# Vector-engine schedule of the feed-forward layer where plain products hand over to Strassen quads: taps, combines, weight splits and gated products of the second trip

A Trainium2 kernel in raw Bass, reviewed for correctness before it was run.

## The reference

~~~python
import jax, jax.numpy as jnp
from jax import lax
import numpy as np
D_MODEL = 1024
BATCH = 1
SEQ = 1024
DEPTH = 2
N_A_LAYERS = DEPTH // 2
N_B_LAYERS = DEPTH - N_A_LAYERS
CHUNK = 128
SGU_WIDTH = D_MODEL
SGU_GROUPS = 8
SGU_GROUP_DIM = SGU_WIDTH // SGU_GROUPS
HEAD_DIM = 64
N_Q_HEADS = D_MODEL // HEAD_DIM
N_KV_HEADS = 4
Q_PER_KV = N_Q_HEADS // N_KV_HEADS
WINDOW = 128
BLOCK = WINDOW
D_FF = ((8 * D_MODEL // 3 + 255) // 256) * 256
CONV_WIDTH = 3
EPS = 1e-6
kernel_name = "yoco_gmlp_swa_sink_convffn"
def rms_norm(x, g):
    xf = x.astype(jnp.float32)
    y = xf * lax.rsqrt(jnp.mean(xf * xf, axis=-1, keepdims=True) + EPS)
    return (y * g.astype(jnp.float32)).astype(x.dtype)
def alibi_slopes(n_heads):
    h = jnp.arange(1, n_heads + 1, dtype=jnp.float32)
    return jnp.exp2(-8.0 * h / n_heads)
def causal_depthwise_conv(h, w, b):
    c = h.shape[-1]
    y = lax.conv_general_dilated(
        h, w[:, None, :].astype(h.dtype), window_strides=(1,),
        padding=[(CONV_WIDTH - 1, 0)], dimension_numbers=("NWC", "WIO", "NWC"),
        feature_group_count=c)
    return y + b.astype(h.dtype)
def conv_ffn(x, g_norm, w_in, conv_w, conv_b, w_out):
    h = rms_norm(x, g_norm)
    hu = causal_depthwise_conv(h @ w_in, conv_w, conv_b)
    gate, up = jnp.split(hu, 2, axis=-1)
    return (jax.nn.silu(gate) * up) @ w_out
def chunked_sgu(x, g_norm, w_in, g_v, w_s, b_s, w_out):
    b, s, _ = x.shape
    nc = s // CHUNK
    h = rms_norm(x, g_norm)
    z = jax.nn.gelu(h @ w_in, approximate=False)
    u, v = jnp.split(z, 2, axis=-1)
    v = rms_norm(v, g_v).reshape(b, nc, CHUNK, SGU_GROUPS, SGU_GROUP_DIM)
    tril = jnp.tril(jnp.ones((CHUNK, CHUNK), dtype=bool))
    w_causal = jnp.where(tril[None], w_s, 0).astype(v.dtype)
    sv = jnp.einsum("gts,bnsgc->bntgc", w_causal, v) + b_s.T.astype(v.dtype)[None, None, :, :, None]
    y = u.reshape(b, nc, CHUNK, SGU_GROUPS, SGU_GROUP_DIM) * sv
    return y.reshape(b, s, SGU_WIDTH) @ w_out
def to_band(t):
    b, s, hk, hd = t.shape
    blk = t.reshape(b, s // BLOCK, BLOCK, hk, hd)
    prev = jnp.pad(blk[:, :-1], ((0, 0), (1, 0), (0, 0), (0, 0), (0, 0)))
    return jnp.concatenate([prev, blk], axis=2)
def shared_kv(x, g_kv, w_kv, g_k):
    b, s, _ = x.shape
    kv = rms_norm(x, g_kv) @ w_kv
    k, v = jnp.split(kv, 2, axis=-1)
    k = rms_norm(k.reshape(b, s, N_KV_HEADS, HEAD_DIM), g_k)
    v = v.reshape(b, s, N_KV_HEADS, HEAD_DIM)
    return to_band(k), to_band(v)
def swa_sink_attention(x, k_band, v_band, g_norm, w_q, g_q, sinks, w_o):
    b, s, _ = x.shape
    nb = s // BLOCK
    q = (rms_norm(x, g_norm) @ w_q).reshape(b, s, N_Q_HEADS, HEAD_DIM)
    q = rms_norm(q, g_q).reshape(b, nb, BLOCK, N_KV_HEADS, Q_PER_KV, HEAD_DIM)
    logits = jnp.einsum("bntkgd,bnskd->bnkgts", q, k_band).astype(jnp.float32)
    logits = logits * (HEAD_DIM ** -0.5)
    t_idx = jnp.arange(BLOCK)[:, None]
    j_idx = jnp.arange(2 * BLOCK)[None, :]
    dist = t_idx + BLOCK - j_idx
    in_window = (dist >= 0) & (dist < WINDOW)
    first_blk = (jnp.arange(nb) == 0)[:, None, None] & (j_idx < BLOCK)[None]
    mask = in_window[None] & ~first_blk
    slopes = alibi_slopes(N_Q_HEADS).reshape(N_KV_HEADS, Q_PER_KV)
    bias = -slopes[:, :, None, None] * dist.astype(jnp.float32)[None, None]
    logits = jnp.where(mask[None, :, None, None], logits + bias[None, None], -jnp.inf)
    sink = sinks.astype(jnp.float32).reshape(N_KV_HEADS, Q_PER_KV)[None, None, :, :, None, None]
    m = jnp.maximum(jnp.max(logits, axis=-1, keepdims=True), sink)
    p = jnp.exp(logits - m)
    denom = jnp.sum(p, axis=-1, keepdims=True) + jnp.exp(sink - m)
    p = (p / denom).astype(v_band.dtype)
    o = jnp.einsum("bnkgts,bnskd->bntkgd", p, v_band).reshape(b, s, N_Q_HEADS * HEAD_DIM)
    return o @ w_o
def setup_inputs(seed: int = 0) -> dict:
    key = jax.random.key(seed)
    ks = jax.random.split(key, 20)
    def nrm(k, shape, scale):
        return jax.random.normal(k, shape, jnp.float32) * scale
    def gain(k, shape):
        return 1.0 + 0.1 * jax.random.normal(k, shape, jnp.float32)
    qd = N_Q_HEADS * HEAD_DIM
    return {
        "x": nrm(ks[0], (BATCH, SEQ, D_MODEL), 1.0),
        "a_norm": gain(ks[1], (N_A_LAYERS, D_MODEL)),
        "a_w_in": nrm(ks[2], (N_A_LAYERS, D_MODEL, 2 * SGU_WIDTH), D_MODEL ** -0.5),
        "a_v_norm": gain(ks[3], (N_A_LAYERS, SGU_WIDTH)),
        "a_w_s": nrm(ks[4], (N_A_LAYERS, SGU_GROUPS, CHUNK, CHUNK), CHUNK ** -0.5),
        "a_b_s": gain(ks[5], (N_A_LAYERS, SGU_GROUPS, CHUNK)),
        "a_w_out": nrm(ks[6], (N_A_LAYERS, SGU_WIDTH, D_MODEL), SGU_WIDTH ** -0.5),
        "f_norm": gain(ks[7], (DEPTH, D_MODEL)),
        "f_w_in": nrm(ks[8], (DEPTH, D_MODEL, 2 * D_FF), D_MODEL ** -0.5),
        "f_conv_w": nrm(ks[9], (DEPTH, CONV_WIDTH, 2 * D_FF), CONV_WIDTH ** -0.5),
        "f_conv_b": nrm(ks[10], (DEPTH, 2 * D_FF), 0.02),
        "f_w_out": nrm(ks[11], (DEPTH, D_FF, D_MODEL), D_FF ** -0.5),
        "kv_norm": gain(ks[12], (D_MODEL,)),
        "w_kv": nrm(ks[13], (D_MODEL, 2 * N_KV_HEADS * HEAD_DIM), D_MODEL ** -0.5),
        "k_norm": gain(ks[14], (HEAD_DIM,)),
        "b_norm": gain(ks[15], (N_B_LAYERS, D_MODEL)),
        "b_w_q": nrm(ks[16], (N_B_LAYERS, D_MODEL, qd), D_MODEL ** -0.5),
        "b_q_norm": gain(ks[17], (N_B_LAYERS, HEAD_DIM)),
        "b_sinks": nrm(ks[18], (N_B_LAYERS, N_Q_HEADS), 1.0),
        "b_w_o": nrm(ks[19], (N_B_LAYERS, qd, D_MODEL), qd ** -0.5),
    }
def reference(x, a_norm, a_w_in, a_v_norm, a_w_s, a_b_s, a_w_out,
              f_norm, f_w_in, f_conv_w, f_conv_b, f_w_out,
              kv_norm, w_kv, k_norm,
              b_norm, b_w_q, b_q_norm, b_sinks, b_w_o):
    k_band = None
    v_band = None
    for layer in range(DEPTH):
        if layer < N_A_LAYERS:
            i = layer
            x = x + chunked_sgu(x, a_norm[i], a_w_in[i], a_v_norm[i], a_w_s[i], a_b_s[i], a_w_out[i])
        else:
            j = layer - N_A_LAYERS
            x = x + swa_sink_attention(x, k_band, v_band, b_norm[j], b_w_q[j], b_q_norm[j],
                                       b_sinks[j], b_w_o[j])
        x = x + conv_ffn(x, f_norm[layer], f_w_in[layer], f_conv_w[layer], f_conv_b[layer],
                         f_w_out[layer])
        if layer == N_A_LAYERS - 1:
            k_band, v_band = shared_kv(x, kv_norm, w_kv, k_norm)
    return x
_drawn_inputs = setup_inputs
def setup_inputs(seed=0):
    import zlib
    import numpy as np
    out = dict(_drawn_inputs(seed))
    spreads = {}
    factors = {'f_conv_b': 3.245, 'k_norm': 3.597, 'b_norm': 3.514, 'b_q_norm': 3.514, 'b_sinks': 8.0}
    for name, (base, spread) in spreads.items():
        noise = np.random.default_rng([zlib.crc32(name.encode()), seed]).standard_normal(out[name].shape)
        drawn = base * np.exp(spread * noise) if base else spread * noise
        out[name] = __import__('jax').numpy.asarray(drawn.astype(out[name].dtype))
    for name, factor in factors.items():
        out[name] = (out[name] * factor).astype(out[name].dtype)
    return out
~~~

## The kernel before

This version passed the check below.

Parts that the change does not touch are left out, as marked.

~~~python
from contextlib import ExitStack
import concourse.bass as bass
from concourse import mybir
P = 128
D = 1024
T = 1024
KT = D // P
NCH = T // P
HALF = T // 2
HD = 64
NKV = 4
QPK = 4
FF = 2816
FT = FF // P
PAIRS = FT // 2
HB = 1024
RING = 2
EPS = 1e-6
MASKED = 1e30
ALU = mybir.AluOpType
ACT = mybir.ActivationFunctionType
F32 = mybir.dt.float32
F32R = mybir.dt.float32r
AX_X = mybir.AxisListType.X
COL_A_NORM = 0
COL_F_NORM = COL_A_NORM + KT
COL_KV_NORM = COL_F_NORM + 2 * KT
COL_B_NORM = COL_KV_NORM + KT
COL_A_V = COL_B_NORM + KT
COL_QG = COL_A_V + KT
COL_KG = COL_QG + 1
COL_SINK = COL_KG + 1
COL_CONV = COL_SINK + 16
N_PARAM = COL_CONV + 2 * 4 * 2 * FT
R_BANK = ((6, 7), (2, 5), (6, 7), (2, 5))
SPREAD_AT = {0: 0, 1: 2, 3: 4}
LOADS_BEFORE_KV = 4 * KT // 2
ADDED = (0, 14, 30, 44)
OUTS_A = 2 * KT
COLS_A = D // 512
COLS_ALL = (D + 2 * NKV * HD + D) // 512
TILES_A = KT // 2
BANKS_A = OUTS_A // 2
BANKS_B = BANKS_A + NKV * KT
ARENA = 212800
SUB = 4 * P
RING_F = 7
LEAD = 5
QUADS = 2 * PAIRS
STEPS = 7 * PAIRS
PLAIN_W = 8
PLAIN_P = 16
FW_IN = PLAIN_W + 7 * (QUADS - 2)
FW = FW_IN + STEPS
PROD_IN = PLAIN_P + 7 * (QUADS - 2)
PROD_F = PROD_IN + STEPS
COPIES = 8 + 2 * (QUADS - 2)
ADDS = 5 * (QUADS - 2)
LOADS_F = QUADS // 2
B11, B21, T1, T4, B22, T2, T3, B12 = range(8)
SUMS = ("S1", "S2", "S3", "S4")
RAW = {"A11": 0, "A12": 1, "A22": 3}
PRODUCTS = {"P1": ("A11", B11, 0, True), "P6": ("S2", T2, 1, True), "P2": ("A12", B21, 0, False),
            "P7": ("S3", T3, 1, False), "P5": ("S1", T1, 2, True), "P4": ("A22", T4, 1, False),
            "P3": ("S4", B22, 2, False)}
ORDER = ("P1", "P6", "P2", "P7", "P5", "P4", "P3")
STEADY = [(q, p) for q in range(2) for p in ORDER]
PLAIN_BANK = (((0, 1), (6, 7)), ((3, 4), (2, 1)))
PLAIN_AT = {(0, 0, 0): 1, (0, 1, 0): 2, (1, 0, 0): 3, (1, 1, 0): 4, (0, 0, 1): 5, (0, 1, 1): 6, (1, 0, 1): 7, (1, 1, 1): 8}
TOKENS_BESIDE = ((), (), (0,), (1,), (2,), (3,), (4, 5), (6, 7))
TAIL = 6 * PAIRS
BANKS_U, BANKS_V = (0, 1, 6, 7), (2, 3, 4, 5)
A12, A11, A21, A22 = range(4)
OUT_STEPS = ("P2", "P1", "P5", "P6", "P4", "P7", "P3")
OUT_DIRECT = {0: (0, A12), 1: (PAIRS, A11), 4: (2 * PAIRS, A22)}
OUT_SUMMED = {2: 32, 3: 48, 6: 64}
OUT_TARGETS = (((0, 0, 1),), ((0, 0, 1),), ((1, 0, -1), (1, 4, 1)), ((1, 0, 1),), ((0, 4, 1),),
               ((0, 4, -1), (1, 4, -1)), ((1, 0, 1),))
OUT_ADDS = [(s, d, half, first + d, sign) for s in range(7) for d in range(4) for half, first, sign in OUT_TARGETS[s]]
TOKEN_GROUPS = ((0, 4), (4, 8), (8, PAIRS))
PRIOR = (9, 10, 13, 11, 12, 15, 16)
# ... lines 82 to 100 left out
class Count:
# ... lines 102 to 109 left out
    def some(self):
        return self.i is not None or self.start + self.n > 0
    def enter(self, i, stride, first=0):
        self.start, self.n = self.start + self.n - first * stride, 0
# ... lines 114 to 118 left out
def build(nc, x_t, w_av, w_au, w_ao, w_f_in, w_f_out, w_kv, w_q, w_o, w_s, b_s, params, c_dram, x_dram, out_t):
    ctx = ExitStack()
    with ctx:
        def sem(name):
            return ctx.enter_context(nc.semaphore(name))
        start = (nc.sbuf_base + 31) // 32 * 32
        plan = [0]
        ctx.enter_context(nc.sbuf_tensor("arena", [P, ARENA // 4], F32))
        def sb(name, shape, dt, at=None):
            size = 4
            for n in shape[1:]:
                size *= n
            if at is not None:
                plan[0] = at
            offset = plan[0]
# ... lines 134 to 216 left out
        banks = ctx.enter_context(nc.psum_tensor("banks", [P, 8, HALF], F32))
# ... lines 218 to 346 left out
        def _(sp):
# ... lines 348 to 366 left out
            sp.dma_start(bs_bc[:, :, :].rearrange("p g t -> p (g t)"),
                         b_s.rearrange("(a n) -> a n", a=1).broadcast_to([P, HB])).then_inc(bs_landed, 16)
            def looped(first, trips, body, strides):
                with sp.Fori(first, first + trips) as i:
                    for c, st in zip(use, strides):
                        c.enter(i, st, first)
                    body(i)
                    for c in use:
                        c.leave(trips)
            def pairs(w, n):
                def body(i):
                    load(0, w[i * 2])
                    load(1, w[i * 2 + 1])
                looped(n[0], n[1], body, (1, 1))
            pairs(w_av, (1, 3))
            pairs(w_au, (0, 4))
# ... lines 383 to 388 left out
            def quad(q, src, splits=None):
                if splits is not None:
                    sp.wait_ge(fw_ready, splits)
                sp.dma_start(raw[q][:, :, :].rearrange("p b c -> p (b c)"), src).then_inc(raw_landed[q], 16)
# ... lines 393 to 518 left out
        def _(pool):
# ... lines 520 to 595 left out
            nc.gpsimd.iota(dist[:, :, :], pattern=[[-P, 2], [-1, P]], base=P, channel_multiplier=1,
                           allow_small_or_imprecise_dtypes=True).then_inc(consts_done, 1)
            pool.wait_ge(consts_done, 4)
            nc.gpsimd.affine_select(out=dist[:, 0, :], in_=dist[:, 0, :], compare_op=ALU.is_gt, fill=MASKED,
# ... lines 600 to 657 left out
        def _(act):
# ... lines 659 to 671 left out
            def root(norm, half):
                c = slice(4 * half, 4 * half + 4)
                act.wait_ge(rec_done, 2 * norm + half + 1)
                nc.scalar.activation(small[:, 2, c], small[:, 3, c], ACT.Sqrt).then_inc(root_done, 1)
            def loop(first, trips, counts, body):
                with act.Fori(first, first + trips) as i:
                    for c, st in counts:
                        c.enter(i, st, first)
                    body(i)
                    for c, st in counts:
                        c.leave(trips)
# ... lines 683 to 819 left out
            def ffn(layer, norm):
                w0, p0, e0, m0 = FW * layer - 6, PROD_F * layer + 2, ADDS * layer - 10, COPIES * layer + 4
                d0, s0, k0 = FT * layer, 4 * (QUADS - 2) * layer - 8, 2 * QUADS * layer
                p2 = PROD_F * layer + PROD_IN
                conv = COL_CONV + layer * 8 * FT
                def upper(i, n, second=False):
                    q, p = STEADY[n % 14]
                    source = PRODUCTS[p][0]
                    if second and n < RING_F:
                        act.wait_ge(prod_full, PROD_F * layer + PRIOR[n])
                    else:
                        act.wait_ge(prod_full, i * 14 + (p0 + n - RING_F + 1))
                    if source in RAW:
                        act.wait_ge(raw_landed[q], i * 16 + 16 * (LOADS_F * layer + n // 14 + 1))
# ... lines 834 to 836 left out
                def plain_copy(q, r, half):
                    act.wait_ge(prod_full, PROD_F * layer + 8 * half + (2 + 2 * q if half else 4 * q) + r + 3)
                    nc.scalar.activation(z_part(q, r, half), banks[:, PLAIN_BANK[q][half][r], :],
                                         ACT.Copy).then_inc(z_copied, 1)
                def copy(i, q, r, product):
                    act.wait_ge(prod_full, product)
                    act.wait_ge(taps_done, i * 4 + (k0 + 2 * q - 2 - r))
                    nc.scalar.activation(z_part(q, r, 0), banks[:, 3 * q, :], ACT.Copy).then_inc(z_copied, 1)
                def tap(i, q, r, plain=False):
                    if plain:
                        act.wait_ge(z_copied, COPIES * layer + PLAIN_AT[q, r, 1])
# ... lines 848 to 859 left out
                def silu(i, r):
                    act.wait_ge(taps_done, i * 4 + (k0 + 2 - r))
                    nc.scalar.activation(y_row(0, r), y_row(0, r), ACT.Silu).then_inc(silu_done, 1)
                def body(i, more=True, second=False):
                    for q in range(2):
                        n = 7 * q
                        end = i * 14 + (p0 + n)
                        upper(i, n + 5, second)
                        tap(i - 1 + q, 1 - q, 0, q == 0 and second)
                        copy(i, q, 1, end + 1)
                        upper(i, n + 6, second)
                        if q == 0:
                            upper(i, 7)
                        elif more:
                            upper(i, 14)
                        if q:
                            silu(i, 1)
                        if second and q == 0:
                            silu(0, 1)
                            silu(0, 0)
                        copy(i, q, 0, end + 3)
                        for m in range(3):
                            if q == 0:
                                upper(i, 8 + m)
                            elif more:
                                upper(i, 15 + m)
                            elif m < 2:
# ... lines 887 to 892 left out
                        if q == 0:
                            upper(i, 11)
                        elif more:
                            upper(i, 18)
                        else:
# ... lines 898 to 928 left out
                def out_phase():
# ... lines 930 to 933 left out
                    for m in range(1, STEPS):
                        if m + 2 < STEPS:
                            gated_upper(m + 2)
                        n = split_at(m)
                        if n is not None and n < STEPS:
                            out_upper(n)
                        if layer == 0 and TAIL <= m < TAIL + KT:
# ... lines 941 to 957 left out
                for t in (T1, T4):
                    for k in range(4):
                        token_upper(layer, t, k)
                upper(1, 0, True)
                upper(1, 1, True)
                act.wait_ge(prod_full, PROD_F * layer + 12)
                for t in (T2, T3):
# ... lines 965 to 968 left out
                for n in (2, 3, 4):
                    upper(1, n, True)
                act.wait_ge(x_saved[1], 16 * (layer + 1))
                tap(0, 0, 1, True)
                tap(0, 0, 0, True)
                for r in range(2):
                    plain_copy(1, r, 1)
                tap(0, 1, 1, True)
                body(1, True, True)
                with act.Fori(2, PAIRS - 1) as i:
                    body(i)
                body(PAIRS - 1, False)
                out_phase()
            ffn(0, 1)
# ... lines 983 to 1056 left out
            def core(j):
                for n in range(NCH):
                    block, more = NCH * j + n, j + 1 < NKV
                    if block >= 2:
                        p_upper((n - 2) % NCH)
                    if block >= 3:
                        o_upper((n - 3) % NCH)
                    if n + 1 < NCH or more:
                        q_copy(2)
                    act.wait_ge(negm_done, blk.now(1))
# ... lines 1067 to 1070 left out
                    nc.scalar.activation(small[:, 7, 4:8], small[:, 6, 4:8], ACT.Exp).then_inc(exp_done, 1)
                    if n + 2 < NCH or more:
                        q_upper((block + 2) // NCH, (block + 2) % NCH)
                    if n in (0, 2):
# ... lines 1075 to 1077 left out
                    if j:
# ... lines 1079 to 1083 left out
                        if n == 7:
                            act.wait_ge(out_full[1], o_outs.now())
                    if more:
                        if n == 3:
                            biases(j + 1)
# ... lines 1089 to 1132 left out
        def _(dve):
# ... lines 1134 to 1170 left out
            def token_root(norm, half, row):
                c = slice(4 * half, 4 * half + 4)
                dve.wait_ge(root_done, 2 * norm + half + 1)
                refine(small[:, row, c], small[:, 2, c], small[:, 1, c], small[:, 3, c])
            def loop(first, trips, counts, body):
                with dve.Fori(first, first + trips) as i:
                    for c, st in counts:
                        c.enter(i, st, first)
                    body(i)
                    for c, st in counts:
                        c.leave(trips)
# ... lines 1182 to 1340 left out
            def ffn(layer, norm, beside, ending):
                w0, p0, e0, m0 = FW * layer - 6, PROD_F * layer + 2, ADDS * layer - 10, COPIES * layer + 4
                d0, k0 = FT * layer, 2 * QUADS * layer
                w2, p2 = FW * layer + FW_IN, PROD_F * layer + PROD_IN
                conv = COL_CONV + layer * 8 * FT
                def lower(i, n):
                    q, p = STEADY[n % 14]
                    dve.wait_ge(fw_hi_done, i * 14 + (w0 + n + 1))
                    nc.vector.tensor_tensor(fw_lo[n % RING_F], weight(q, PRODUCTS[p][0]),
                                            fw_hi[n % RING_F].bitcast(F32), ALU.subtract).then_inc(fw_ready, 1)
                def u2(i, q, end):
                    dve.wait_ge(prod_full, end)
                    dve.wait_ge(z_copied, i * 4 + (m0 + 2 * q + 1))
                    nc.vector.tensor_tensor(z_part(q, 0, 1), banks[:, 3 * q + 1, :], z_part(q, 1, 0),
                                            ALU.subtract).then_inc(z_added, 1)
                def u3(i, q, end):
                    dve.wait_ge(prod_full, end)
                    nc.vector.tensor_tensor(z_part(q, 1, 1), banks[:, 3 * q + 1, :], z_part(q, 1, 0),
                                            ALU.subtract).then_inc(z_added, 1)
                def c22(i, q, end):
                    dve.wait_ge(prod_full, end)
                    dve.wait_ge(z_added, i * 10 + (e0 + 5 * q + 2))
                    nc.vector.tensor_tensor(z_part(q, 1, 1), z_part(q, 1, 1), banks[:, 3 * q + 2, :],
                                            ALU.subtract).then_inc(z_added, 1)
                def c21(i, q, end):
                    dve.wait_ge(prod_full, end)
                    nc.vector.tensor_tensor(z_part(q, 1, 0), banks[:, 3 * q + 1, :], z_part(q, 1, 0),
                                            ALU.subtract).then_inc(z_added, 1)
                def c12(i, q, end):
                    dve.wait_ge(prod_full, end)
                    nc.vector.tensor_tensor(z_part(q, 0, 1), banks[:, 3 * q + 2, :], z_part(q, 0, 1),
                                            ALU.subtract).then_inc(z_added, 1)
                def tap_1(i, q, r):
                    dve.wait_ge(tap_first, i * 4 + (k0 + 2 * q + 2 - r))
                    y, z = y_row(q, r), z_row(q, r)
                    link(nc.vector.scalar_tensor_tensor(
                        out=y[:, 1:T], in0=z[:, 0:T - 1],
                        scalar=par[:, bass.ds(i * 2 + (q * FT + r + conv + 2 * FT), 1)],
                        in1=y[:, 1:T], op0=ALU.mult, op1=ALU.add))
                def tap_2(i, q, r):
                    y, z = y_row(q, r), z_row(q, r)
                    nc.vector.scalar_tensor_tensor(
                        out=y[:, 2:T], in0=z[:, 0:T - 2],
                        scalar=par[:, bass.ds(i * 2 + (q * FT + r + conv), 1)],
                        in1=y[:, 2:T], op0=ALU.mult, op1=ALU.add).then_inc(taps_done, 1)
                def product(i, r):
                    dve.wait_ge(silu_done, i * 2 + (d0 + 2 - r))
                    dve.wait_ge(taps_done, i * 4 + (k0 + 4 - r))
                    nc.vector.tensor_tensor(y_row(1, r), y_row(1, r), y_row(0, r), ALU.mult).then_inc(c_done, 1)
                def body(i, more=True, second=False):
                    for q in range(2):
                        n = 7 * q
                        end = i * 14 + (p0 + n)
                        j, o = i - 1 + q, 1 - q
                        def split(s):
                            if q == 0 or s < 2:
                                lower(i, n + s + 5)
                            elif more:
                                lower(i, n + s + 5)
                            elif s == 3:
                                out_lower(0)
                            elif s == 4:
                                gated_lower(0)
                                out_lower(1)
                            elif s == 5:
                                gated_lower(1)
                                out_lower(2)
                            elif s == 6:
                                gated_lower(2)
                        if q or not second:
                            c12(j, o, end)
                        split(0)
                        tap_1(j, o, 1)
                        split(1)
                        tap_2(j, o, 1)
                        u2(i, q, end + 2)
                        split(2)
                        tap_1(j, o, 0)
                        split(3)
                        tap_2(j, o, 0)
                        u3(i, q, end + 4)
                        split(4)
                        if q == 0:
                            product(i - 1, 1)
                        c22(i, q, end + 5)
                        split(5)
                        if q == 0:
                            product(i - 1, 0)
                        c21(i, q, end + 6)
                        split(6)
                c0, f0 = STEPS * layer, 36 * layer
                def out_lower(n):
                    hi, lo = out_slot(n)
                    if n == TAIL:
                        dve.wait_ge(c_ready, c0 + 5 * PAIRS + 9)
                    dve.wait_ge(fw_hi_done, w2 + n + 1)
                    nc.vector.tensor_tensor(lo, out_weight(n), hi.bitcast(F32), ALU.subtract).then_inc(fw_ready, 1)
                def gated_lower(n):
                    dve.wait_ge(c_hi_done, c0 + n + 1)
                    nc.vector.tensor_tensor(tok_lo[n % 3], out_token(n), tok_hi[n % 3].bitcast(F32),
                                            ALU.subtract).then_inc(c_ready, 1)
                def token_sum(n):
                    s, k = n // PAIRS, n % PAIRS
                    g = min(k // 4, 2)
                    if s == 1:
                        dve.wait_ge(b_landed["b12"][g], 16 * (layer + 1))
                        nc.vector.tensor_tensor(b11[:, k, :], b12[:, k, :], b11[:, k, :],
                                                ALU.subtract).then_inc(token_summed, 1)
                    elif s == 2:
                        dve.wait_ge(b_landed["b22"][g], 16 * (layer + 1))
                        nc.vector.tensor_tensor(b11[:, k, :], b11[:, k, :], b22[:, k, :],
                                                ALU.subtract).then_inc(token_summed, 1)
                    elif s == 3:
                        nc.vector.tensor_tensor(b11[:, k, :], b11[:, k, :], b21[:, k, :],
                                                ALU.add).then_inc(token_summed, 1)
                    elif s == 4:
# ... lines 1457 to 1473 left out
                def out_phase():
                    i = PAIRS - 1
                    c12(i, 1, p2)
                    out_lower(3)
                    tap_1(i, 1, 1)
                    tap_2(i, 1, 1)
                    product(i, 1)
                    gated_lower(3)
                    out_lower(4)
                    tap_1(i, 1, 0)
                    gated_lower(4)
                    tap_2(i, 1, 0)
                    out_lower(5)
                    product(i, 0)
                    for m in range(2, STEPS):
                        if 2 < m < STEPS - 2:
                            gated_lower(m + 2)
                            token_sum(m + 2)
                        if m >= PAIRS and 1 <= m % PAIRS <= 4:
                            out_add(m // PAIRS - 1, m % PAIRS - 1)
                        n = split_at(m)
                        if n is not None and n < STEPS:
                            out_lower(n)
                        if m >= TAIL:
                            beside(m - TAIL)
                    for d in range(4):
                        out_add(6, d)
                for b in (4, 5):
                    block_lower(layer, b)
                mean_square(norm, 1)
                diagonals(norm, 1)
                for b in (6, 7):
                    block_lower(layer, b)
                for k in range(KT):
                    scaled(layer, norm, 1, k)
                    if k:
                        token_lower(layer, (B12, B22)[(k - 1) // 4], (k - 1) % 4)
                token_lower(layer, B22, 3)
                for t, a, b, op in ((T1, B11, B12, ALU.subtract), (T3, B12, B22, ALU.subtract),
                                    (T2, B22, T1, ALU.add), (T4, B21, T2, ALU.subtract)):
                    for m in range(4):
                        if t != T1:
                            dve.wait_ge(t_sums, 16 * layer + sum_at(t, m) - 4)
                        nc.vector.tensor_tensor(t_f32(t, m), t_f32(a, m), t_f32(b, m), op).then_inc(t_sums, 1)
                for t in (T1, T4):
                    for k in range(4):
                        token_lower(layer, t, k)
                lower(1, 0)
                lower(1, 1)
                for t in (T2, T3):
                    for k in range(4):
                        token_lower(layer, t, k)
                for n in (2, 3, 4):
                    lower(1, n)
                for r in (1, 0):
                    tap_1(0, 0, r)
                    tap_2(0, 0, r)
                body(1, True, True)
                loop(2, PAIRS - 3, [(steps, 4)], body)
                body(PAIRS - 1, False)
                out_phase()
                ending()
            def kv_lower(half, k):
                tok = slice(half * HALF, (half + 1) * HALF)
                if half == 0 and k == 0:
                    dve.wait_ge(fw_ready, FW_IN + TAIL)
                    dve.wait_ge(c_ready, TAIL)
                dve.wait_ge(h_hi_done, 16 + 8 * half + k + 1)
                nc.vector.tensor_tensor(h_lo_b[:, k, tok], xT[:, half, k, :], h_hi_b[:, k, tok].bitcast(F32),
                                        ALU.subtract).then_inc(h_ready[k % 2], 1)
            def beside_0(m):
                if m < KT:
                    kv_lower(0, m)
                elif m < KT + 2:
                    split(m - KT)
            def ending_0():
                for k in range(KT):
                    kv_lower(1, k)
                for half in range(2):
                    for k in range(1, KT):
                        add_square(2, k, half)
            ffn(0, 1, beside_0, ending_0)
            heads = Count()
            def head_norm(s, dst):
                n = heads.add()
                dve.wait_ge(hsq_done, n)
                link(nc.vector.tensor_reduce(small[:, 1, :],
                                             nrm[:, 0:2, :].rearrange("p a (h d) -> p (a h) d", d=HD),
                                             AX_X, ALU.add))
                link(nc.vector.tensor_tensor(by_token(small[:, 1, :]), by_token(small[:, 1, :]), r_square, ALU.mult))
                link(nc.vector.tensor_scalar(small[:, 1, :], small[:, 1, :], EPS, None, ALU.add))
                nc.vector.reciprocal(small[:, 3, :], small[:, 1, :]).then_inc(hms_done, 1)
                dve.wait_ge(hroot, n)
                refine(small[:, 2, :], small[:, 2, :], small[:, 1, :], small[:, 3, :])
                link(nc.vector.tensor_tensor(by_token(small[:, 2, :]), by_token(small[:, 2, :]), r_token, ALU.mult))
                nc.vector.tensor_tensor(dst, flat(4 * s, 4).rearrange("p (h d) -> p h d", d=HD),
                                        small[:, 2, :].unsqueeze(2).broadcast_to([P, NCH * QPK, HD]),
                                        ALU.mult).then_inc(cols_free[s], 1)
            def by_token(row):
                return row.rearrange("p (n h) -> p n h", h=NKV)
            r_token = small[:, 0, 0:NCH].unsqueeze(2).broadcast_to([P, NCH, NKV])
            r_square = small[:, 0, NCH:2 * NCH].unsqueeze(2).broadcast_to([P, NCH, NKV])
            split(0)
# ... lines 1577 to 1621 left out
            def core(j):
                sinks = par[:, COL_SINK + j * QPK:COL_SINK + (j + 1) * QPK]
                dve.wait_ge(bias_done, grp.now())
                for n in range(NCH):
                    block, more = NCH * j + n, j + 1 < NKV
                    b0 = 1 if n == 0 else 0
                    dve.wait_ge(lg_full, blk.now(1))
# ... lines 1629 to 1643 left out
                    if block >= 3:
                        o_lower((n - 3) % NCH)
                    outs_now = j > 0 or n == 7
                    if outs_now:
                        add_step_outs(n, (0,))
# ... lines 1649 to 1651 left out
                    if outs_now:
                        add_step_outs(n, (1,))
                    if more and n == 7:
                        keys_lower()
                    blk.add()
# ... lines 1657 to 1697 left out
        def _(pe):
            use = [Count() for _ in range(RING)]
            def loop(first, trips, counts, body):
                with pe.Fori(first, first + trips) as i:
                    for c, st in counts:
                        c.enter(i, st, first)
                    body(i)
                    for c, st in counts:
                        c.leave(trips)
            def mean(norm, half, added):
                pe.wait_ge(sq_added, added)
                for t in range(4):
                    mm = nc.tensor.matmul(banks[:, R_BANK[norm][half], t:t + 1], acc[:, half, t * P:(t + 1) * P],
                                          ones[:, 0:1], start=True, stop=True)
                mm.then_inc(ms_full, 1)
            def spread(norm, half):
                pe.wait_ge(diag_done, SPREAD_AT[norm] + half + 1)
                nc.tensor.matmul(banks[:, R_BANK[norm][half], :], ones[:, :], acc[:, half, :], start=True,
                                 stop=True).then_inc(r_full, 1)
            def h_wait(norm, half, k):
                pe.wait_ge(h_ready[k % 2], 8 * norm_at(norm) + 4 * half + k // 2 + 1)
            def three(out, w_h, w_l, m_h, m_l, start, stop, **kw):
                nc.tensor.matmul(out, w_h, m_h, start=start, stop=False, **kw)
                nc.tensor.matmul(out, w_h, m_l, start=False, stop=False, **kw)
                return nc.tensor.matmul(out, w_l, m_h, start=False, stop=stop, **kw)
            cols = [Count(1), Count(1)]
            def columns(s, h_hi, h_lo, norm=None, beside={}):
                pe.wait_ge(cols_free[s], cols[s].now())
                def piece(n, k):
                    bank, c0, kh, k4 = 4 * s + n // 2, n % 2 * 256, k // 4, k % 4
                    return three(banks[:, bank, c0:c0 + 256],
                                 h_hi[:, k, n * P:(n + 1) * P], h_lo[:, k, n * P:(n + 1) * P],
                                 w_hi[:, kh, k4 * 256:(k4 + 1) * 256], w_lo[:, kh, k4 * 256:(k4 + 1) * 256],
                                 k == 0 and n % 2 == 0, k == KT - 1, skip_group_check=True)
                for half in range(2):
                    for kh in range(2):
                        if half == 0:
                            pe.wait_ge(w_ready[kh], use[kh].add())
                        if norm is not None:
                            for k in range(4 * kh, 4 * kh + 4):
                                h_wait(norm, half, k)
# ... lines 1739 to 1793 left out
            def mix(g):
# ... lines 1795 to 1798 left out
                for n in range(NCH):
                    to = banks[:, 4 + n // 2, n % 2 * 256:(n % 2 + 1) * 256]
                    nc.tensor.matmul(to, vn_hi[:, n, :], w, start=True, stop=False)
                    mm = nc.tensor.matmul(to, vn_lo[:, n, :], w, start=False, stop=True)
                mm.then_inc(mix_full, 1)
                g_n.add()
# ... lines 1805 to 1851 left out
            def ffn(layer, norm):
                w0, p0, e0, m0 = FW * layer - 6, PROD_F * layer + 2, ADDS * layer - 10, COPIES * layer + 4
                r0, f0 = 32 * layer, 16 * layer
                w2, p2 = FW * layer + FW_IN, PROD_F * layer + PROD_IN
# ... lines 1856 to 1879 left out
                def part(n, q, p, k):
                    t, bank, start = PRODUCTS[p][1:]
                    f = slice(k * P, (k + 1) * P)
                    return three(banks[:, 3 * q + bank, :], fw_hi[n % RING_F][:, f], fw_lo[n % RING_F][:, f],
                                 t_hi[t][:, k, :], t_lo[t][:, k, :], start and k == 0, k == 3,
                                 skip_group_check=True)
                def operands(i, n):
                    pe.wait_ge(fw_ready, i * 14 + (w0 + n + 1))
                evicted = {(0, "P1"): (0, 0, 0), (0, "P6"): (1, 1, 1), (0, "P5"): (1, 0, 1),
                           (1, "P1"): (1, 0, 0), (1, "P6"): (1, 1, 0)}
                for n in range(14):
# ... lines 1891 to 1904 left out
                    mm.then_inc(prod_full, 1)
                def body(i):
                    for n in range(14):
                        q, p = STEADY[n]
# ... lines 1909 to 1926 left out
                with pe.Fori(2, PAIRS) as i:
                    body(i)
                c0, a0 = STEPS * layer, 36 * layer
                def out_step(n):
# ... lines 1931 to 1940 left out
                    for d in range(4):
# ... lines 1942 to 1944 left out
                        mm = three(banks[:, (BANKS_U, BANKS_V)[s % 2][d], :], hi[:, f], lo[:, f],
                                   tok_hi[n % 3], tok_lo[n % 3], k == 0 and s not in (3, 5), k == PAIRS - 1,
                                   skip_group_check=True)
                        if k == PAIRS - 1 and d < 3:
                            mm.then_inc(f_full, 1)
# ... lines 1950 to 1972 left out
            def logits(n, off):
# ... lines 1974 to 1977 left out
                for h in range(QPK):
                    to = banks[:, h // 2, h % 2 * 256:(h % 2 + 1) * 256]
                    nc.tensor.matmul(to, qT[:, h, :], kT_hi[:, k0:k0 + 256], start=True, stop=False)
                    mm = nc.tensor.matmul(to, qT[:, h, :], kT_lo[:, k0:k0 + 256], start=False, stop=True)
                mm.then_inc(lg_full, 1)
            def weighted(m, off=0, wait_o=True):
                pe.wait_ge(pT_ready, blk.now(off - 1))
                if wait_o:
# ... lines 1986 to 1994 left out
                mm.then_inc(o_full, 1)
            def p_transpose(m, prior=True):
                pe.wait_ge(p_done, blk.now())
                if prior:
# ... lines 1999 to 2006 left out
            def step_out(n, which):
                half, dt = step_outs(n)[which]
                if which == 0:
                    if n == 1 or n == 7:
                        slot = 1 if n == 1 else 0
                        pe.wait_ge(w_ready[slot], use[slot].add())
                    if n == 3 or n == 7:
                        pe.wait_ge(o_ready, blk.now(-3))
                attn_out(half, dt)
# ... lines 2016 to 2021 left out
            def core(j):
                for n in range(NCH):
                    block, more = NCH * j + n, j + 1 < NKV
                    last = n == NCH - 1
                    if more or not last:
                        q_transpose(2)
                    if j or last:
                        step_out(n, 0)
                        step_out(n, 1)
                    if last and more:
                        pe.wait_ge(lg_done, blk.now(1))
                        keys_transpose()
                    if j == 0 and not last:
                        logits(n + 1, 2)
                    if block:
                        p_transpose((n - 1) % NCH, block > 1)
                    if j and not last:
                        logits(n + 1, 2)
                    if block >= 2:
                        weighted((n - 2) % NCH, 0, block > 2)
                    if last and more:
                        pe.wait_ge(kT_ready, grp.now())
                        logits(0, 2)
# ... lines 2045 to 2071 left out
def kernel(**inputs):
# ... lines 2073 to 2090 left out
    params = np.concatenate(
        [per_tile(a["a_norm"]), per_tile(a["f_norm"]), per_tile(a["kv_norm"]), per_tile(a["b_norm"]),
         per_tile(a["a_v_norm"]), np.tile(a["b_q_norm"].reshape(HD, 1), (2, 1)),
         np.tile(a["k_norm"].reshape(HD, 1), (2, 1)), np.tile(a["b_sinks"].reshape(1, -1), (P, 1)), *conv], 1)
# ... lines 2095 to 2108 left out
    }
    nc = bacc.Bacc("TRN2", target_bir_lowering=False, num_devices=1)
    feeds, args = {}, []
    for name, array in arrays.items():
        feeds[f"in_{name}"] = np.ascontiguousarray(array)
        args.append(nc.dram_tensor(f"in_{name}", array.shape, F32, kind="ExternalInput").ap())
    args.append(nc.dram_tensor("c_scratch", (2 * FT, P, T), F32).ap())
    args.append(nc.dram_tensor("x_scratch", (2, P, KT, HALF), F32).ap())
    args.append(nc.dram_tensor("out_t", (D, T), F32, kind="ExternalOutput").ap())
# ... lines 2118 to 2121 left out
~~~

## The change

The first steady trip of each feed-forward layer gets its own Vector-engine schedule, `second_quads()`, in place of a flag in the general `body`. The combines `u2`, `u3`, `c22` and `c21` of the first Strassen quad move ahead of some of the convolution taps left over from the plain products. The TensorEngine, which waits for those combines before it reuses a bank, should then stall less, and the taps, weight splits and gated products fill the gaps. `body` now takes the quads it should run, and trip 1 calls it for quad 1 only.

~~~diff
--- before.py
+++ after.py
@@ -1386,10 +1386,33 @@
                 def product(i, r):
                     dve.wait_ge(silu_done, i * 2 + (d0 + 2 - r))
                     dve.wait_ge(taps_done, i * 4 + (k0 + 4 - r))
                     nc.vector.tensor_tensor(y_row(1, r), y_row(1, r), y_row(0, r), ALU.mult).then_inc(c_done, 1)
-                def body(i, more=True, second=False):
-                    for q in range(2):
+                def second_quads():
+                    end = p0 + 14
+                    tap_1(0, 0, 1)
+                    tap_2(0, 0, 1)
+                    lower(1, 5)
+                    u2(1, 0, end + 2)
+                    tap_1(0, 0, 0)
+                    tap_2(0, 0, 0)
+                    u3(1, 0, end + 4)
+                    lower(1, 6)
+                    c22(1, 0, end + 5)
+                    tap_1(0, 1, 1)
+                    lower(1, 7)
+                    tap_2(0, 1, 1)
+                    c21(1, 0, end + 6)
+                    lower(1, 8)
+                    tap_1(0, 1, 0)
+                    lower(1, 9)
+                    tap_2(0, 1, 0)
+                    lower(1, 10)
+                    product(0, 1)
+                    lower(1, 11)
+                    product(0, 0)
+                def body(i, more=True, quads=(0, 1)):
+                    for q in quads:
                         n = 7 * q
                         end = i * 14 + (p0 + n)
                         j, o = i - 1 + q, 1 - q
                         def split(s):
@@ -1406,10 +1429,9 @@
                                 gated_lower(1)
                                 out_lower(2)
                             elif s == 6:
                                 gated_lower(2)
-                        if q or not second:
-                            c12(j, o, end)
+                        c12(j, o, end)
                         split(0)
                         tap_1(j, o, 1)
                         split(1)
                         tap_2(j, o, 1)
@@ -1524,12 +1546,10 @@
                     for k in range(4):
                         token_lower(layer, t, k)
                 for n in (2, 3, 4):
                     lower(1, n)
-                for r in (1, 0):
-                    tap_1(0, 0, r)
-                    tap_2(0, 0, r)
-                body(1, True, True)
+                second_quads()
+                body(1, True, (1,))
                 loop(2, PAIRS - 3, [(steps, 4)], body)
                 body(PAIRS - 1, False)
                 out_phase()
                 ending()
~~~

## The check

The check is the build for the chip, then a run in the instruction-level simulator with its race detector on. The run must end, and the outputs must be finite and agree with the reference within bounds. The ways it can end:

A. it passes
B. a data race: two accesses to the same memory (SBUF, PSUM or DRAM) that nothing orders, a PSUM bank conflict among them
C. a semaphore race: a wait that different increments can meet, or an increment or clear that is not ordered with a wait and can change what the wait sees
D. deadlock or hang: instructions wait on each other for ever, whether the build finds the cycle, the simulator stops, or the run times out
E. NaN or inf turns up in an output or on the way
F. wrong values: finite, but they differ from the reference by more than the check allows
G. a read of memory that was never written or still holds another tile's data, or an access out of bounds
H. the build refuses the kernel: no space, an operand or instruction that the hardware rules do not allow, or a check of the builder such as low-precision accumulation
I. the chip stops the program with an error

## The review, before the run

The change only reorders Vector instructions, so the risk lies in dependences that were held by program order on that engine rather than by a semaphore of their own.

**z rows of quad 0 (least trusted place).** `z_part` and `z_row` take no trip index, so trip 0 and trip 1 share storage. In trip 0, `plain_copy` fills `z_part(q, r, half)` for both halves. `tap_1(0, 0, 0)` and `tap_2(0, 0, 0)` then read `z_row(0, 0)` over `z[:, 0:T - 1]` and `z[:, 0:T - 2]`.

In trip 1, `u2(1, 0, …)` writes `z_part(0, 0, 1)`, the second token half of that same row. The aliasing is confirmed by ACT's `copy`. It waits for `taps_done` at `i * 4 + (k0 + 2 * q - 2 - r)`, which is k0+1 for row 1 and k0+2 for row 0, before it overwrites `z_part(0, r, 0)`.

`u2` has no `taps_done` wait of its own. It waits for `prod_full` and for `z_copied` at `4 + m0 + 1`, the ninth copy of layer 0. That is `copy(1, 0, 1)`, which follows only the row 1 tap (k0+1). Protection of row 0 came purely from program order on the Vector engine and its own `link` waits: the old loop `for r in (1, 0)` ran both taps before `body(1, True, True)`, which ran the linked `tap_1(0, 1, 1)` before `u2`.

The new order is `tap_2(0, 0, 1)`, `lower(1, 5)`, `u2(1, 0, end + 2)`, `tap_1(0, 0, 0)`, `tap_2(0, 0, 0)`. So `u2` overwrites columns 512–1023 of `z_row(0, 0)` before the row 0 taps read them.

**What orders that write and read.** `u2` increments `z_added`. `tap_1(0, 0, 0)` waits only for `tap_first` at k0+2, and ACT raises that before it enters `body(1)`. Nothing makes the tap wait for the `u2` write just ahead of it.

This kernel fences dependent Vector instructions even on one engine: `link(...)` after `tap_1`, `z_added` before `c22`, `taps_done` before `product`. The Trainium skill's VectorE page says the drain between two Vector instructions does not make a read-after-write safe. The detector should therefore report the overlap on `z_row(0, 0)`.

If the detector accepted program order, `y` columns from 513 on would take partial Strassen sums of trip 1. That would spoil one gate tile over half the tokens in each layer, giving finite wrong values.

**u3 and row 1: safe.** `u3` writes `z_part(0, 1, 1)` after `tap_2(0, 0, 1)`, and the ninth copy already waited for that tap.

**ACT's own first tap: safe.** ACT issues `tap(0, 0, 0, True)` before `copy(1, 0, 1)`, whose `z_copied` increment `u2` waits for.

**Deadlock: none found.**
- `u3` needs four products and `c22` five, so weight splits 0 to 4 suffice, and all are issued earlier.
- `c21` needs six products, and `lower(1, 5)` precedes it.
- `lower(1, 8)` needs ACT to pass `silu(0, 0)` and `copy(1, 0, 0)`, which need `taps_done` k0+2. Both row taps come earlier.
- `product(0, 1)` follows `lower(1, 10)` and precedes `lower(1, 11)`. An ACT wait on it before `upper(1, 11)` would still resolve.

**Counts: unchanged.**
- `fw_ready` rises for splits 5 to 11 in order.
- `z_added` keeps the order u2, u3, c22, c21, and `c12` follows in `body(1, True, (1,))` with j=1, o=0.
- `taps_done` keeps the order (0,0,1), (0,0,0), (0,1,1), (0,1,0).
- `c_done` still comes from `product(0, 1)` and then `product(0, 0)`.
- The unconditional `c12` is right, because quad 0 of trip 1 no longer passes through `body`.

**Banks: safe.** `u2`, `u3`, `c22` and `c21` keep their `prod_full` waits and relative order. Taps of quad 1 touch `z_row(1, r)`, and no combine of quad 0 writes those rows.

**Build, shapes, memory: safe.** No operand, shape or allocation changes. Every buffer read here was written earlier.

Chances: A 4%, B 72%, C 1%, D 4%, E 1%, F 17%, G 1%, H 0%, I 0%.

Forecast: B

## The result

The version failed with a data race.

~~~text
RaceCondition: Single-core race (core 0)
READ(xT_49) without proper synchronization with prior op WRITE(xT_49) which is DVE instruction #271, but this READ is only synchronized with DVE instructions through #269.
Prior Instruction I-4615 : DVE TensorTensor wait:S[z_copied]>=9 out=[dt.float32@xT_49_set+512:[[8192, 128], [1, 512]]] in=[dt.float32@banks_set+512:[[4096, 128], [1, 512]], dt.float32@xT_49_set+1024:[[8192, 128], [1, 512]]] op=AluOpType.subtract  update:S[z_added]++1
Current Instruction I-4617 : DVE TensorScalarPtr wait:S[tap_first]>=2 out=[dt.float32@xT_49_set+4097:[[8192, 128], [1, 1023]]] in=[dt.float32@xT_49_set:[[8192, 128], [1, 1023]], dt.float32@par_50_set+110:[[418, 128], [1, 1]], dt.float32@xT_49_set+4097:[[8192, 128], [1, 1023]]] op0=AluOpType.mult reverse0=False op1=AluOpType.add reverse1=False apply_transpose=False is_tensor_scalar_addr=False is_scalar_tensor_tensor=True is_tensor_tensor_scan=False negate_second_output=False  update:S[dve_step]++1
~~~

## The repair

A later version passed the same check. Against the failing version:

~~~diff
--- before.py
+++ after.py
@@ -1342,39 +1342,41 @@
                 w0, p0, e0, m0 = FW * layer - 6, PROD_F * layer + 2, ADDS * layer - 10, COPIES * layer + 4
                 d0, k0 = FT * layer, 2 * QUADS * layer
                 w2, p2 = FW * layer + FW_IN, PROD_F * layer + PROD_IN
                 conv = COL_CONV + layer * 8 * FT
                 def lower(i, n):
                     q, p = STEADY[n % 14]
                     dve.wait_ge(fw_hi_done, i * 14 + (w0 + n + 1))
                     nc.vector.tensor_tensor(fw_lo[n % RING_F], weight(q, PRODUCTS[p][0]),
                                             fw_hi[n % RING_F].bitcast(F32), ALU.subtract).then_inc(fw_ready, 1)
-                def u2(i, q, end):
+                aside = nrm[:, 2, 0:HALF]
+                def u2(i, q, end, to=None):
                     dve.wait_ge(prod_full, end)
                     dve.wait_ge(z_copied, i * 4 + (m0 + 2 * q + 1))
-                    nc.vector.tensor_tensor(z_part(q, 0, 1), banks[:, 3 * q + 1, :], z_part(q, 1, 0),
+                    nc.vector.tensor_tensor(z_part(q, 0, 1) if to is None else to, banks[:, 3 * q + 1, :], z_part(q, 1, 0),
                                             ALU.subtract).then_inc(z_added, 1)
                 def u3(i, q, end):
                     dve.wait_ge(prod_full, end)
                     nc.vector.tensor_tensor(z_part(q, 1, 1), banks[:, 3 * q + 1, :], z_part(q, 1, 0),
                                             ALU.subtract).then_inc(z_added, 1)
                 def c22(i, q, end):
                     dve.wait_ge(prod_full, end)
                     dve.wait_ge(z_added, i * 10 + (e0 + 5 * q + 2))
                     nc.vector.tensor_tensor(z_part(q, 1, 1), z_part(q, 1, 1), banks[:, 3 * q + 2, :],
                                             ALU.subtract).then_inc(z_added, 1)
                 def c21(i, q, end):
                     dve.wait_ge(prod_full, end)
                     nc.vector.tensor_tensor(z_part(q, 1, 0), banks[:, 3 * q + 1, :], z_part(q, 1, 0),
                                             ALU.subtract).then_inc(z_added, 1)
-                def c12(i, q, end):
+                def c12(i, q, end, part=None):
                     dve.wait_ge(prod_full, end)
-                    nc.vector.tensor_tensor(z_part(q, 0, 1), banks[:, 3 * q + 2, :], z_part(q, 0, 1),
+                    nc.vector.tensor_tensor(z_part(q, 0, 1), banks[:, 3 * q + 2, :],
+                                            z_part(q, 0, 1) if part is None else part,
                                             ALU.subtract).then_inc(z_added, 1)
                 def tap_1(i, q, r):
                     dve.wait_ge(tap_first, i * 4 + (k0 + 2 * q + 2 - r))
                     y, z = y_row(q, r), z_row(q, r)
                     link(nc.vector.scalar_tensor_tensor(
                         out=y[:, 1:T], in0=z[:, 0:T - 1],
                         scalar=par[:, bass.ds(i * 2 + (q * FT + r + conv + 2 * FT), 1)],
                         in1=y[:, 1:T], op0=ALU.mult, op1=ALU.add))
                 def tap_2(i, q, r):
@@ -1386,19 +1388,19 @@
                 def product(i, r):
                     dve.wait_ge(silu_done, i * 2 + (d0 + 2 - r))
                     dve.wait_ge(taps_done, i * 4 + (k0 + 4 - r))
                     nc.vector.tensor_tensor(y_row(1, r), y_row(1, r), y_row(0, r), ALU.mult).then_inc(c_done, 1)
                 def second_quads():
                     end = p0 + 14
                     tap_1(0, 0, 1)
                     tap_2(0, 0, 1)
                     lower(1, 5)
-                    u2(1, 0, end + 2)
+                    u2(1, 0, end + 2, aside)
                     tap_1(0, 0, 0)
                     tap_2(0, 0, 0)
                     u3(1, 0, end + 4)
                     lower(1, 6)
                     c22(1, 0, end + 5)
                     tap_1(0, 1, 1)
                     lower(1, 7)
                     tap_2(0, 1, 1)
                     c21(1, 0, end + 6)
@@ -1424,19 +1426,19 @@
                                 out_lower(0)
                             elif s == 4:
                                 gated_lower(0)
                                 out_lower(1)
                             elif s == 5:
                                 gated_lower(1)
                                 out_lower(2)
                             elif s == 6:
                                 gated_lower(2)
-                        c12(j, o, end)
+                        c12(j, o, end, aside if len(quads) == 1 else None)
                         split(0)
                         tap_1(j, o, 1)
                         split(1)
                         tap_2(j, o, 1)
                         u2(i, q, end + 2)
                         split(2)
                         tap_1(j, o, 0)
                         split(3)
                         tap_2(j, o, 0)
~~~

## Which parts matter

Each of these was run through the same check:

- only the part of the repair at lines 1351 to 1354 (from `def u2(i, q, end):`) of the failing version: failed with a data race, as before
- only the part of the repair at lines 1369 to 1371 (from `def c12(i, q, end):`) of the failing version: failed with a data race, as before
- the repair without its part at lines 1395 to 1395 (from `u2(1, 0, end + 2)`) of the failing version: failed with a data race, as before
- the repair without its part at lines 1433 to 1433 (from `c12(j, o, end)`) of the failing version: gave wrong values ("output 0 (1, 1024, 1024): relative error 3.376e-01 (under 2e-2 is asked for); farthest at (0, 961, 346): -3.2700719833374023 for 1.3334155082702637")

## Why

**The fault.** `z_part` and `z_row` carry no trip index, so trip 0 and trip 1 share the same rows. The old code ran the taps of row 0 in `for r in (1, 0):` before `body(1, True, True)`. Both taps therefore read trip 0's row before `u2` of trip 1 wrote its second half. `second_quads()` reverses this with `u2(1, 0, end + 2)`, then `tap_1(0, 0, 0)`, then `tap_2(0, 0, 0)`.

**The message, decoded.** In layer 0, `m0` is 4, so `u2(1, 0, …)` waits for `z_copied` at 1·4 + 4 + 0 + 1 = 9, which is the prior instruction's wait. It reads bank 1 (`banks_set+512`) and writes columns 512–1023 of the row (`xT_49_set+512`).

The current instruction is `tap_1(0, 0, 0)`. It waits for `tap_first` at 0 + 0 + 0 + 2 − 0 = 2. Its scalar index is COL_CONV + 2·FT = 66 + 44 = 110, which is `par_50_set+110`. It reads 1023 columns from `xT_49_set`, so columns 512–1022 overlap the write.

No semaphore orders the two. The tap waits only for `tap_first`, and ACT raises that without reference to `u2`. `u2`'s own increment goes to `z_added`, which `c22` waits for, and `c22` comes later.

The bound #269 fits the code. The ninth copy waits for `taps_done` at 4 − 3 = 1, which `tap_2(0, 0, 1)` raises. Between that tap and `u2` (#271) the code has one further Vector instruction, `lower(1, 5)`.

**More than a missing wait.** The tap needs trip 0's data, and by then `u2` has replaced half of it. By the code, a wait on `z_added` before the tap would order this pair and leave wrong values (not run). The order itself is wrong for a shared row.

**The repair.** It keeps the new schedule and gives `u2` a different destination, `aside = nrm[:, 2, 0:HALF]`, for this one quad.
- `u2(1, 0, end + 2, aside)` stops the write into `z_row(0, 0)`, so the row 0 taps see trip 0's values.
- `c12(j, o, end, aside if len(quads) == 1 else None)` makes the later combine take U2 from `aside` and write the result to `z_part(0, 0, 1)`. Only `body(1, True, (1,))` has one quad. There j = 1 and o = 0, so this is the matching `c12`, and it comes after both row 0 taps. `c22`'s wait on `z_added` (at 2 in layer 0) has by then covered `u2`.
- The new parameters in `u2` and `c12` do nothing by themselves, because their defaults keep the old operands. They are needed so that the two calls can pass `aside`.

The runs of parts agree. Either definition alone still races, and so does the repair without the changed `u2` call. Without the changed `c12` call the race is gone but the values are wrong, with relative error 3.376e-01. In that case `u2`'s result sits in `aside` while `c12` subtracts what trip 0 left in `z_part(0, 0, 1)`. The call to `u2` removes the race, the call to `c12` keeps the arithmetic right, and together they are a cure.

The rest of the reordering, the `quads` argument and the now unconditional `c12` stay in the passing version and are not the fault.

**Not settled.** The error the failing version would give with program order enforced was not run. The message concerns layer 0 only; layer 1 executes the same code. `tap_2(0, 0, 0)` reads columns 512–1021 of the same write, but the tool names only `tap_1`. The other uses of `nrm[:, 2, …]` are mostly left out above; that it is free here rests on the passing run.

## On a chip

Harm is to be expected on a chip: `u2` is issued before the taps on the same engine, so columns the tap should read from trip 0 would mostly hold trip 1's partial sums, giving finite wrong values. The Trainium skill's page "VectorE: DVE Perf Modes" adds that a back-to-back read after a write without a semaphore can see part of the data stale, so the mixture of old and new columns would not be dependable. This rests on the code and that page; nothing was run on a chip.

## The review in hindsight

The review named the fault, the two instructions and the letter. The deciding step was to ask what had protected row 0 before the change: "Protection of row 0 came purely from program order" on the Vector engine and its own `link` waits. It got there by noticing that `z_part` has no trip index and by computing that, of the two quad 0 rows, the ninth `z_copied` increment waits for the taps of row 1 and not for those of row 0. It then checked that `tap_first` says nothing about `u2`.

It also saw that the order was wrong for the values, apart from the missing synchronisation, and predicted finite wrong values if program order were accepted. The shape of the repair bears this out: it moves the data aside instead of adding a wait.

Its arithmetic agrees with the waits printed by the tool, 9 and 2. Nothing it cleared as safe was contradicted by a run.

## What to carry to other kernels

When instructions on one engine are reordered, list every buffer without a trip index and ask which read of the old trip used to precede which write of the new one. A dependence held by program order and the `link` waits along it has no semaphore of its own to complain when it is reversed. If the write must move early, one way is to send it to a separate buffer, after checking that the buffer is free from that write to its last read and that a wait orders the two, and to redirect its later reader too: here, redirecting the writer alone removed the race and gave wrong values. On the Vector engine, issue order alone does not make a following read safe.
